# A change to a kernel

A Trainium2 kernel in raw Bass. Each change is traced through the code before it is run; then its result is given, and at the end why.

## The inputs

From the reference program:

~~~python
D_MODEL = 1024
BATCH = 1
SEQ = 128
DEPTH = 2
DEC_BATCH = 1
DEC_SEQ = 512
PAST_LEN = 128
GRID_W = 64
BLOCK = 128
A_HEADS = 8
A_KV_HEADS = 2
A_HEAD_DIM = 64
WINDOW = 128
B_HEADS = 4
B_DK = 128
B_DV = 128
CHUNK = 64
SHORT_CONV = 3
C_HEADS = 8
C_Q_LORA = 384
C_KV_LORA = 256
C_NOPE = 128
C_ROPE = 64
C_V = 128
D_FF = 2816
FFN_CONV = 3
ROPE_BASE = 10000.0
EPS = 1e-6
N_MOD = 6
A_Q = A_HEADS * A_HEAD_DIM
A_KV = A_KV_HEADS * A_HEAD_DIM
B_QK = B_HEADS * B_DK
B_VW = B_HEADS * B_DV
B_CONV_CH = 2 * B_QK + B_VW
EVEN_IN = A_Q + 2 * A_KV + B_CONV_CH + B_VW + 4 * B_HEADS
EVEN_OUT = A_Q + B_VW
ODD_IN = C_Q_LORA + C_KV_LORA + C_ROPE
kernel_name = "hybrid_diffusion_prefix_trunk_step"
~~~

The reference program's inputs, by name, type and shape:

~~~text
x_prompt: float32 [1, 128, 1024]
x_sample: float32 [1, 512, 1024]
cache_attn_k: float32 [1, 1, 128, 2, 64]
cache_attn_v: float32 [1, 1, 128, 2, 64]
state_delta_fwd: float32 [1, 1, 4, 128, 128]
state_delta_bwd: float32 [1, 1, 4, 128, 128]
cache_mla_ckv: float32 [1, 1, 128, 256]
cache_mla_kpe: float32 [1, 1, 128, 64]
c: float32 [1, 1024]
c_ctx: float32 [1024]
w_mod: float32 [2, 1024, 6144]
b_mod: float32 [2, 6144]
norm_pre: float32 [2, 2, 1024]
norm_post: float32 [2, 2, 1024]
ffn_w_up: float32 [2, 1024, 5632]
ffn_conv: float32 [2, 3, 5632]
ffn_w_down: float32 [2, 2816, 1024]
ev_w_in: float32 [1, 1024, 2832]
ev_conv: float32 [1, 3, 1536]
ev_a_log: float32 [1, 2, 4]
ev_dt_bias: float32 [1, 2, 4]
ev_sink: float32 [1, 8]
ev_out_norm: float32 [1, 128]
ev_w_out: float32 [1, 1024, 1024]
od_w_in: float32 [1, 1024, 704]
od_q_norm: float32 [1, 384]
od_kv_norm: float32 [1, 256]
od_w_q_up: float32 [1, 384, 1536]
od_w_kv_up: float32 [1, 256, 2048]
od_w_out: float32 [1, 1024, 1024]
~~~

## The kernel

This version passes the check below. Parts that the changes do not touch are left out, as marked.

~~~python
from contextlib import ExitStack
import numpy as np
import concourse.bass as bass
from concourse import mybir
ALU = mybir.AluOpType
ACT = mybir.ActivationFunctionType
AX_X = mybir.AxisListType.X
F32 = mybir.dt.float32
F32R = mybir.dt.float32r
P = 128
D = 1024
KD = D // P
PROMPT, SAMPLE, PAST = 128, 512, 128
P0, S0 = 1, 130
TW = 644
HW = TW // 2
CONDS = ((0, P0, P0 + PROMPT), (1, S0, S0 + SAMPLE))
TILES = [P0] + [S0 + P * t for t in range(SAMPLE // P)]
NT = len(TILES)
GRID_W = 64
A_HEADS, A_HD = 8, 64
A_Q, A_KV = 512, 128
B_HEADS = 4
C_HEADS, C_Q, C_KV, C_NOPE, C_ROPE, C_V = 8, 384, 256, 128, 64, 128
D_FF = 2816
FCH = D_FF // P
FH = FCH // 2
EPS = 1e-6
BIG = 1e30
LEVELS = 7
KMAX = FH
V_C, V_PRE, V_POST, V_ECONV, V_QN, V_KVN, V_ON = 0, 16, 48, 80, 116, 119, 121
# ... lines 33 to 40 stand in the diff
    row, col = i[:, None], i[None, :]
    out = np.zeros((P, N_CONST, P), np.float32)
    out[:, C_ID] = row == col
# ... lines 44 to 52 left out
    ang = np.concatenate([(t // GRID_W).astype(np.float32)[:, None] * inv,
                          (t % GRID_W).astype(np.float32)[:, None] * inv], axis=-1)
    cos, sin = np.cos(ang), np.sin(ang)
# ... lines 56 to 65 stand in the diff
        out[:, C_LEVEL + lv] = -low.astype(np.float32)
        out[:, C_LEVEL + LEVELS + lv] = -low.T.astype(np.float32)
# ... lines 68 to 79 left out
def build(nc, a, outs):
# ... lines 81 to 90 left out
    def S(name):
        if name not in sems:
            sems[name] = stack.enter_context(nc.semaphore(name))
        return sems[name]
# ... lines 95 to 99 left out
        before = NORMS[:[name for name, _, _ in NORMS].index(tag)]
# ... lines 101 to 110 left out
    def both(kind, c, n):
        return S(kind), 2 * n - 1 + c
# ... lines 113 to 116 left out
    def region(n):
        o = at[0]
        at[0] += al(n)
        return o
    def place(name, shape, off, dt=F32):
        return nc.alloc_sbuf_tensor_at(name, [P] + shape, dt, offset=BASE + 4 * off)
    R_X = region(KD * TW)
    R_H = region(2 * KD * TW)
    R_G = region(2 * al(FH * TW))
    R_F = region(KD * TW)
    R_RAW = region(2 * KMAX * P)
# ... lines 128 to 134 stand in the diff
    R_SC = region(48)
    R_T = region(6 * al(TW))
# ... lines 137 to 141 left out
    Gl = place("g_lo", [FH, TW], R_G + al(FH * TW), F32R)
    F = place("f_t", [KD, TW], R_F)
    RAW = [place(f"w_raw{s}", [KMAX, P], R_RAW + s * KMAX * P) for s in range(2)]
# ... lines 145 to 151 stand in the diff
    PG = [[place(f"post_gain{l}{i}", [16], R_MOD + 256 + 16 * (2 * l + i)) for i in range(2)] for l in range(2)]
    EPSC = place("eps", [8], R_EPS)
# ... lines 154 to 158 left out
    TN = [tslot("scaled0", 4), tslot("scaled1", 5)]
    U = [tslot("u0", 0), tslot("u1", 1)]
# ... lines 161 to 167 stand in the diff
    SCE = place("silu_e", [16], R_SC + 16)
    SCR = place("silu_r", [16], R_SC + 32)
    QA = place("qa_ka_va", [6, TW], R_G)
    QKV = place("qkv_b", [12, TW], R_G + 6 * TW)
    SG = place("silu_gate", [4, TW], R_G + 18 * TW)
    AB = tslot("ab_rows", 4)
    KTOK = place("k_tok", [NT, 4, P], R_F)
# ... lines 175 to 185 left out
    BETA = gate("beta", NT * 8)
    GC = gate("decay_sum", NT * 8)
    GT = gate("decay_total", NT * 8)
    EB = gate("beta_decay", NT * 8)
    EK = gate("key_decay", NT * 8)
    DTB = gate("dt_bias_b", 8)
    EAL = gate("neg_exp_a_log", 8)
    ELC = [gate(f"tile_decay{c}", 4) for c in range(2)]
    def hslot(name, i, dt=F32):
        return place(name, [4, P], R_H + 512 * i, dt)
# ... lines 196 to 213 stand in the diff
    ASM = place("attn_small", [256], R_T + 3072)
    OA = [place(f"o_attn{s}", [512], R_F + 512 * s) for s in range(2)]
    KW = PAST + TW
    AKT = [place(f"k_attn{g}", [KW], R_F + 1024 + g * al(KW)) for g in range(2)]
# ... lines 218 to 228 left out
    CQ = gslot("cq", [3, TW])
    CKV = gslot("ckv", [2, KW])
# ... lines 231 to 234 left out
    KPT = gslot("kpe_two", [KW])
# ... lines 236 to 244 left out
    CSM = place("c_small", [256], R_T + 2560)
    ROT = place("rotated", [512], R_T + 2816)
    PS = stack.enter_context(nc.psum_tensor("ps", [P, 8 * 512], F32))
    def bank(b, n=512, p=P):
        return PS[0:p, b * 512:b * 512 + n]
# ... lines 250 to 253 left out
    def const(c, n=1):
        return CT[:, c, :] if n == 1 else CT[:, c:c + n, :]
    IDENT, ONES = const(C_ID), const(C_ONES)
# ... lines 257 to 278 left out
    def tile_of(r, c):
        return 0 if r == NT - 1 else (1 + r if c == 0 else NT - 1 - r)
    ATT = list(range(1, NT)) + [0]
    def att_local(t):
        return (128, 256) if t == 0 else (128 if t == 1 else 0, 384 if t == NT - 1 else 512)
    def att_tiles(t):
# ... lines 285 to 290 stand in the diff
        return m[:, j, :] if isinstance(j, int) else m[:, bass.ds(j, 1), :].rearrange("p o c -> p (o c)")
    def vcol(base, j):
        return VC[:, base + j:base + j + 1] if isinstance(j, int) else VC[:, bass.ds(j + base, 1)]
    def q4(ap):
        return ap.rearrange("p (h c) -> p h c", c=P)
# ... lines 296 to 299 left out
    def att_copy_a(act, u):
        t, h = ALLU[u]
        c0, c1 = att_local(t)
# ... lines 303 to 312 left out
    with stack:
        block = stack.enter_context(nc.Block())
        @block.sync
        def _(sp):
# ... lines 317 to 319 left out
            def load(n, src, slot=None, k=None):
# ... lines 321 to 323 left out
                sp.dma_start(RAW[slot][:, 0:k, 0:src.shape[-1]], src).then_inc(w_landed[slot], 16)
            def load_two(n, srcs):
                raw_free(n)
                for r in range(2):
# ... lines 328 to 334 stand in the diff
            rows(VR[0], V_POST, a["norm_post"].rearrange("l i (k p) -> (l i k) p", p=P))
# ... lines 336 to 343 left out
            rows(VR[3], 8, a["b_mod"].rearrange("l (m p) -> (l m) p", p=P))
# ... lines 345 to 365 stand in the diff
            for c, name in enumerate(("state_delta_fwd", "state_delta_bwd")):
                sp.dma_start(ST[c][:, :, :], a[name][0, 0].rearrange("h k v -> k h v")).then_inc(S("side_landed"), 16)
            sp.wait_ge(S("l2_done"), 8)
# ... lines 369 to 377 left out
            sp.dma_start(AV[:, NT, :], a["cache_attn_v"][0, 0].rearrange("t g d -> t (g d)")).then_inc(S("side_landed"), 16)
            sp.dma_start(SNK[:, :], a["ev_sink"].broadcast_to([P, 8])).then_inc(S("side_landed"), 16)
            sp.wait_ge(S("k_out_rows"), 1)
# ... lines 381 to 386 stand in the diff
                for half in range(2):
                    n0, j0 = N0_FFN[l] + half * (2 * FH + KD), half * FH
# ... lines 389 to 423 left out
            for t in range(NT):
                sp.wait_ge(S("y_rows_a"), t + 1)
                sp.wait_ge(S("y_rows_v"), t + 1)
                dst = y_prompt[0] if t == 0 else y_sample[0, (t - 1) * P:t * P, :]
# ... lines 428 to 430 left out
        def _(pool):
# ... lines 432 to 437 left out
            def zero_gaps(sem, *matrices):
                for x in matrices:
                    pool.memset(x[:, :, 0:1], 0.0)
                    pool.memset(x[:, :, P0 + PROMPT:S0], 0.0)
                    last = pool.memset(x[:, :, S0 + SAMPLE:TW], 0.0)
# ... lines 443 to 448 stand in the diff
            for n in range(N0_EVEN_IN, N0_EVEN_IN + 23):
                lo(n + 2)
                if n == 2:
                    pool.wait_ge(S("x_turned"), 2 * NT)
                    pool.memset(QKV[:, :, 0:1], 0.0)
# ... lines 454 to 470 stand in the diff
            for n in range(N0_EVEN_OUT, N0_EVEN_OUT + 8):
                lo(n + 2)
            def ffn(l):
# ... lines 474 to 480 left out
                for half in range(2):
                    n0 = N0_FFN[l] + half * (2 * FH + KD)
                    c0 = FH * (2 * l + half)
# ... lines 484 to 504 left out
        def _(act):
# ... lines 506 to 524 left out
            def pre_norm(tag, l, i, ready):
                squares(tag, lambda k: X[:, k, :], ready, KD)
                rstd(tag, D)
                for k in range(KD):
                    for q, c0, c1 in CONDS:
                        act.wait_ge(*of("scaled", tag, 2 * k + q + 1))
                        col = 2 * (3 * i * 8 + k) + q
# ... lines 532 to 538 left out
            act.activation(SCE[:, :], VC[:, 0:16], ACT.Exp, scale=-1.0).then_inc(S("exp_c"), 1)
            for t in range(NT):
# ... lines 541 to 548 stand in the diff
            act.wait_ge(S("eps_set"), 1)
# ... lines 550 to 600 left out
            for t in range(NT):
                act.wait_ge(S("kv_turned"), 2 * t + 1)
                act.activation(KTOK[:, t, :, :], bank(4 + 2 * (t % 2)).rearrange("p (h c) -> p h c", c=P), ACT.Copy
                               ).then_inc(S("k_tok"), 1)
# ... lines 605 to 640 stand in the diff
                act.wait_ge(S("od_gaps"), 1)
# ... lines 642 to 803 left out
        def _(dve):
            steps = {}
            def step(ins, signal="dve_step"):
                steps[signal] = steps.get(signal, 0) + 1
                ins.then_inc(S(signal), 1)
                dve.wait_ge(S(signal), steps[signal])
# ... lines 810 to 836 left out
            def post_norm(tag, l, i):
                sums(tag, KD)
                dve.wait_ge(*of("rstd", tag, 1))
                for k in range(KD + 1):
                    if k < KD:
                        for q, c0, c1 in CONDS:
                            if k >= 2:
                                dve.wait_ge(*of("x", tag, 2 * (k - 2) + q + 1))
                            dve.scalar_tensor_tensor(TN[k % 2][:, c0:c1], F[:, k, c0:c1],
                                                     PG[l][i][:, 2 * k + q:2 * k + q + 1], RST[:, c0:c1],
                                                     ALU.mult, ALU.mult).then_inc(S("norm_delta"), 1)
                    if k >= 1:
                        for q, c0, c1 in CONDS:
# ... lines 850 to 870 stand in the diff
            dve.wait_ge(S("vec_turned"), 4)
            dve.tensor_copy(VC[:, 0:122], bank(4, 122)).then_inc(S("vec_cols"), 1)
            dve.tensor_copy(VC[:, 128:488], PS[:, 4 * 512 + 128:4 * 512 + 488]).then_inc(S("vec_cols"), 1)
# ... lines 874 to 876 left out
            dve.tensor_tensor(SCX[:, :], SCR[:, :], VC[:, 0:16], ALU.mult).then_inc(S("silu_c"), 1)
            for t in range(NT):
# ... lines 879 to 887 stand in the diff
                dve.wait_ge(*evacuated(6 + c))
                dve.scalar_tensor_tensor(y[:, 1:643], u[:, 0:642], VC[:, V_ECONV + c:V_ECONV + c + 1], y[:, 1:643],
                                         ALU.mult, ALU.add).then_inc(S("e_conv"), 1)
# ... lines 891 to 914 left out
                dve.tensor_copy(VTOK[:, t, :, :], q4(bank(5 + 2 * (t % 2)))).then_inc(S("v_tok"), 1)
            dve.wait_ge(S("decay_cols"), 1)
            for d in range(2):
                dve.tensor_copy(gates(GC)[:, :, d, :], PS[:, 20 * d:20 * d + 20].rearrange("p (t h) -> p t h", h=4))
            step(dve.tensor_copy(GT[:, :], PS[:, 40:80]))
# ... lines 920 to 989 stand in the diff
                    dve.wait_ge(*both("os_done", c, r + 1))
# ... lines 991 to 997 left out
                        dve.tensor_copy(ST[c][:, :, :], q4(bank(4 * c + 2))).then_inc(S("state_done"), 1)
                    dst = OD[:, :, T0:T0 + P]
                    first = r < 2 or (r == NT - 1 and c == 0)
# ... lines 1001 to 1056 left out
            for u, (t, h) in enumerate(ALLU):
                s = u % 2
                c0, c1 = att_local(t)
# ... lines 1060 to 1069 left out
                if h == 4 and t != ATT[0]:
                    att_lo(ATT.index(t) - 1)
# ... lines 1072 to 1077 stand in the diff
                    dve.tensor_copy(halves(F[:, m, :]), pair(2 * ((n0 + m) % 2))).then_inc(evac_v, 1)
            def ffn(l):
                for half in range(2):
                    n0 = N0_FFN[l] + half * (2 * FH + KD)
                    c0 = FH * (2 * l + half)
                    v0 = V_FCONV + 3 * l * 2 * FCH + half * FH
# ... lines 1084 to 1181 left out
        def _(pe):
# ... lines 1183 to 1206 left out
            def norm_stat(tag):
                pe.wait_ge(*of("sum", tag, CHUNKS[tag]))
# ... lines 1209 to 1226 stand in the diff
                turn(PS[:, 4 * 512 + 128 * b:4 * 512 + 128 * b + n], VR[b][0:n, :], n).then_inc(S("vec_turned"), 1)
            pe.wait_ge(S("x_landed"), 16 * NT)
            for t in range(NT):
                for part, sem in ((0, "x_evac_a"), (1, "x_evac_v")):
                    if t:
                        pe.wait_ge(S(sem), t)
                    for k in range(4):
# ... lines 1234 to 1245 stand in the diff
                proj(n, H)
# ... lines 1247 to 1254 stand in the diff
            pe.wait_ge(*of("ln", "l2", 8))
            for t in range(NT):
                turn(PS[:, 6 * 512 + 16 * t:6 * 512 + 16 * t + 16], AB[0:16, TILES[t]:TILES[t] + P], 16).then_inc(S("ab_turned"), 1)
# ... lines 1258 to 1260 left out
                for kind, sem in ((1, "k_tok"), (2, "v_tok")):
# ... lines 1262 to 1269 left out
            pe.matmul(PS[:, 20:40], const(C_TRIL), gates(G)[:, :, 1, :], start=True, stop=True)
            pe.matmul(PS[:, 40:80], ONES, G[:, :], start=True, stop=True).then_inc(S("decay_cols"), 1)
# ... lines 1272 to 1278 stand in the diff
            for r in range(NT):
                n0 = LEVELS * r
                for c in range(2):
                    t = tile_of(r, c)
                    T0 = TILES[t]
# ... lines 1284 to 1286 left out
                    for h in range(4):
                        g0 = 8 * t + 4 * c + h
# ... lines 1289 to 1345 stand in the diff
                        pe.wait_ge(*both("w_written", c, r + 1))
# ... lines 1347 to 1349 left out
                for c in range(2):
# ... lines 1351 to 1356 stand in the diff
                        pe.matmul(hb(4 * c + 1, h), VB[c][:, h, :], DQ[c][:, h, :], start=(r == NT - 1), stop=True)
# ... lines 1358 to 1418 left out
            for u in range(len(ALLU) + 2):
# ... lines 1420 to 1423 left out
                if u >= 2:
# ... lines 1425 to 1430 stand in the diff
            pe.wait_ge(S("on_lo"), 1)
# ... lines 1432 to 1434 left out
            def ffn(l, tag):
# ... lines 1436 to 1438 left out
                for half in range(2):
                    n0 = N0_FFN[l] + half * (2 * FH + KD)
# ... lines 1441 to 1572 left out
def kernel(**inputs):
# ... lines 1574 to 1578 left out
    ins = {name: nc.dram_tensor(f"in_{name}", v.shape, mybir.dt.from_np(v.dtype), kind="ExternalInput").ap()
# ... lines 1580 to 1584 left out
~~~

## The check

Each version is built for the chip and then run in the instruction-level simulator with its race detector on. The run must end, and the outputs must be finite and agree with the reference within bounds. A version can fail by a data race, a semaphore race, a deadlock, NaN or inf, wrong values, a read of memory that it has not written, or a refusal by the build. The simulator fills memory that was never written with NaN and refuses most reads of bytes that still belong to an earlier tile. The race detector takes semaphore waits and drains, with what follows from them, as order. Queue order serves between TensorE's matmuls and transposes, except in the row-tile case below; on another engine it does not order a compute instruction's write after an earlier compute instruction's read, whatever the distance. It also counts as data races, when nothing orders them, two engines on one PSUM bank and 32-partition quadrant, reads included; two matmuls from different row tiles of one tiling mode into one bank and quadrant; and two Pool instructions in which different Q7 cores both read or both write the same 16 partitions, the cores being counted from each operand's start partition. A wait on an engine's compute instruction covers its earlier compute instructions. Most reads of SBUF or PSUM bytes last written under another tensor's name are refused, padding included.

## Change 1, to the kernel above

~~~diff
--- before.py
+++ after.py
@@ -33,8 +33,7 @@
 V_FCONV, V_BMOD = 128, 392
 (C_ID, C_ONES, C_SWAP, C_TRIU, C_TRIL) = range(5)
 C_AMASK, C_COS, C_SIN = 5, 9, 13
-C_BL, C_BU, C_NBL, C_NBU = 17, 18, 19, 20
-C_LEVEL = 21
+C_LEVEL = 17
 N_CONST = C_LEVEL + 2 * LEVELS
 def shape_constants():
     i = np.arange(P)
@@ -56,10 +55,6 @@
     sign = np.where((i // 32) % 2 == 0, -1.0, 1.0).astype(np.float32)
     out[:, C_COS:C_COS + 4] = cos[:, i % 32].T.reshape(P, 4, P)
     out[:, C_SIN:C_SIN + 4] = (sin[:, i % 32].T * sign[:, None]).reshape(P, 4, P)
-    out[:, C_BL] = np.where(row > col, 0.0, BIG)
-    out[:, C_BU] = np.where(row < col, 0.0, BIG)
-    out[:, C_NBL] = np.where(row >= col, 0.0, -BIG)
-    out[:, C_NBU] = np.where(row <= col, 0.0, -BIG)
     for lv in range(LEVELS):
         s = 1 << lv
         low = ((row // s) % 2 == 1) & (col // s == row // s - 1)
@@ -128,7 +123,6 @@
     R_W = region(4 * KMAX * P)
     R_CONST = region(17 * P)
     R_DC = region((N_CONST - 17) * P)
-    R_I4 = region(4 * P)
     R_VC = region(512)
     R_MOD = region(2 * 96 + 4 * 16 + 4 * 16)
     R_EPS = region(8)
@@ -145,7 +139,6 @@
     WH = [place(f"w_hi{s}", [KMAX, P], R_W + s * KMAX * P, F32R) for s in range(2)]
     WL = [place(f"w_lo{s}", [KMAX, P], R_W + (2 + s) * KMAX * P, F32R) for s in range(2)]
     CT = place("consts", [N_CONST, P], R_CONST)
-    I4 = place("ident_r", [4, P], R_I4, F32R)
     VC = place("vec_cols", [512], R_VC)
     MOD = [place(f"mod{l}", [96], R_MOD + 96 * l) for l in range(2)]
     PA = [[place(f"pre_gain{l}{i}", [16], R_MOD + 192 + 16 * (2 * l + i)) for i in range(2)] for l in range(2)]
@@ -161,7 +154,7 @@
     Y = [tslot("conv0", 2), tslot("conv1", 3)]
     SILU_A = tslot("silu_a", 4)
     GP = tslot("gated", 5)
-    MW = [place(f"w_mod_raw{s}", [KD, P], R_F + s * KD * P) for s in range(4)]
+    MWS = [place("w_shift", [KD, D], R_H), place("w_scale", [KD, D], R_G + NT * D)]
     XR = [place(f"x_rows{t}", [D], R_G + D * t) for t in range(NT)]
     VR = [place(f"vec_rows{b}", [P], R_T + P * b) for b in range(4)]
     SCX = place("silu_c", [16], R_SC)
@@ -196,18 +189,18 @@
     DA = [hslot(f"d_a{c}", 9 * c + 0) for c in range(2)]
     DQ = [hslot(f"d_qk{c}", 9 * c + 1) for c in range(2)]
     QG = [hslot(f"q_decay{c}", 9 * c + 2) for c in range(2)]
-    BS = [hslot(f"level_b{c}", 9 * c + 3, F32R) for c in range(2)]
-    KBE = [hslot(f"k_beta_decay{c}", 9 * c + 3) for c in range(2)]
-    ZS = [hslot(f"level_z{c}", 9 * c + 4, F32R) for c in range(2)]
-    VB = [hslot(f"v_beta{c}", 9 * c + 4) for c in range(2)]
-    TS = [hslot(f"t_inv{c}", 9 * c + 5, F32R) for c in range(2)]
+    BS = [[hslot(f"level_b{c}{x}", 9 * c + (3, 7)[x]) for x in range(2)] for c in range(2)]
+    VB = [hslot(f"v_beta{c}", 9 * c + 3) for c in range(2)]
+    KBE = [hslot(f"k_beta_decay{c}", 9 * c + 7) for c in range(2)]
+    ZS = [hslot(f"level_z{c}", 9 * c + 4) for c in range(2)]
+    TS = [hslot(f"t_inv{c}", 9 * c + 5) for c in range(2)]
     UU = [hslot(f"u_tok{c}", 9 * c + 5) for c in range(2)]
-    RS = [hslot(f"r_inv{c}", 9 * c + 6, F32R) for c in range(2)]
+    RS = [hslot(f"r_inv{c}", 9 * c + 6) for c in range(2)]
     WT = [hslot(f"w_t{c}", 9 * c + 6) for c in range(2)]
-    RF = [hslot(f"r_fine{c}", 9 * c + 7) for c in range(2)]
     KL = [hslot(f"k_state{c}", 9 * c + 8) for c in range(2)]
     ST = [hslot(f"state{c}", 18 + c) for c in range(2)]
     OD = place("o_delta", [4, TW], R_G + 14 * TW)
+    MW = [place(f"w_mod_raw{s}", [KD, P], R_G + 6 * TW + s * KD * P) for s in range(4)]
     SM = [place(f"scores{s}", [512], R_T + 512 * s) for s in range(2)]
     PR = [place(f"probs{s}", [512], R_T + 1024 + 512 * s) for s in range(2)]
     PT = [place(f"probs_t{s}", [512], R_T + 2048 + 512 * s) for s in range(2)]
@@ -285,6 +278,15 @@
         if t == 0:
             return [(128, 0)]
         return ([(0, t - 1)] if t > 1 else []) + [(128, t), (256, NT)] + ([(384, t + 1)] if t < NT - 1 else [])
+    def cols(m, s, odd):
+        return m[:, :, :].rearrange("p h (b two s) -> p (h b) two s", two=2, s=s)[:, :, odd, :]
+    def cols1(m, h, s, odd):
+        return m[:, h, :].rearrange("p (b two s) -> p b two s", two=2, s=s)[:, :, odd, :]
+    def compact(b, s, h=None):
+        ap = bank(b, 256) if h is None else PS[:, b * 512 + 64 * h:b * 512 + 64 * h + 64]
+        return ap.rearrange("p (b s) -> p b s", s=s)
+    def per_head(m, g0):
+        return m[:, g0:g0 + 4].unsqueeze(2).broadcast_to([P, 4, P])
     ALLU = [(t, h) for t in ATT for h in range(A_HEADS)]
     ODDU = [(h, t) for h in range(C_HEADS) for t in ATT]
     def row(m, j):
@@ -328,7 +330,8 @@
                     sp.dma_start(RAW[n % 2][:, 0:BL[n][1], 64 * r:64 * r + 64], srcs[r]).then_inc(w_landed[n % 2], 16)
             def rows(dst, r0, src):
                 sp.dma_start(dst[r0:r0 + src.shape[0], :], src).then_inc(S("vec_landed"), 16)
-            sp.dma_start(CT[:, :, :], a["consts"].rearrange("p (c n) -> p c n", n=P)).then_inc(S("consts_landed"), 16)
+            consts = a["consts"].rearrange("p (c n) -> p c n", n=P)
+            sp.dma_start(CT[:, 0:C_LEVEL, :], consts[:, 0:C_LEVEL, :]).then_inc(S("consts_landed"), 16)
             rows(VR[0], V_C, a["c_ctx"].rearrange("(k p) -> k p", p=P))
             rows(VR[0], V_C + 8, a["c"].rearrange("b (k p) -> (b k) p", p=P))
             rows(VR[0], V_PRE, a["norm_pre"].rearrange("l i (k p) -> (l i k) p", p=P))
@@ -345,21 +348,18 @@
             for t in range(NT):
                 src = a["x_prompt"][0] if t == 0 else a["x_sample"][0, (t - 1) * P:t * P, :]
                 sp.dma_start(XR[t][:, :], src).then_inc(S("x_landed"), 16)
-            for l in range(2):
-                wm = a["w_mod"][l].rearrange("(k p) m -> p k m", p=P)
-                for s in range(4):
-                    if l:
-                        sp.wait_ge(S("mod_block_done"), 48 * l + s - 3)
-                    sp.dma_start(MW[s][:, :, :], wm[:, :, P * s:P * s + P]).then_inc(S(f"mod_landed{s}"), 16)
-                with sp.Fori(1, 12) as i:
-                    for s in range(4):
-                        sp.wait_ge(S("mod_block_done"), 4 * i + (48 * l + s - 3))
-                        sp.dma_start(MW[s][:, :, :], wm[:, :, bass.ds(i * 512 + P * s, P)]).then_inc(S(f"mod_landed{s}"), 16)
+            wm = [a["w_mod"][l].rearrange("(k p) m -> p k m", p=P) for l in range(2)]
+            for part in range(2):
+                for q in range(2):
+                    m0 = part * D + q * D // 2
+                    sp.dma_start(MWS[part][:, :, q * D // 2:(q + 1) * D // 2], wm[0][:, :, m0:m0 + D // 2]
+                                 ).then_inc(S("mod_first_landed"), 16)
             for c in range(4):
                 load_two(c, [ein_v[:, :, 64 * h:64 * h + 64] for h in (c, c + 4)])
             for c in range(4, 22):
                 load(c, ein_v[:, :, c * P:(c + 1) * P])
             load(22, ein_v[:, :, 22 * P:22 * P + 16])
+            sp.dma_start(CT[:, C_LEVEL:, :], consts[:, C_LEVEL:, :]).then_inc(S("consts_landed"), 16)
             for m in range(2):
                 load(N0_EVEN_OUT + m, eout_v[:, :, m * P:(m + 1) * P])
             sp.wait_ge(proj_done, N0_EVEN_IN + 23)
@@ -381,6 +381,18 @@
             sp.dma_start(new_k[0, 0].rearrange("t g d -> t (g d)"), AKO[:, :]).then_inc(S("out_written"), 16)
             sp.wait_ge(S("v_rows"), 1)
             sp.dma_start(new_v[0, 0].rearrange("t g d -> t (g d)"), AV[:, 0, :]).then_inc(S("out_written"), 16)
+            for l, first, count in ((0, 16, 8), (1, 0, 12)):
+                done = 16 + 32 * l
+                for s in range(4):
+                    if l:
+                        sp.wait_ge(S("mod_block_done"), done + s - 3)
+                    m0 = (first + s) * P
+                    sp.dma_start(MW[s][:, :, :], wm[l][:, :, m0:m0 + P]).then_inc(S(f"mod_landed{s}"), 16)
+                with sp.Fori(1, count) as i:
+                    for s in range(4):
+                        sp.wait_ge(S("mod_block_done"), 4 * i + (done + s - 3))
+                        sp.dma_start(MW[s][:, :, :], wm[l][:, :, bass.ds(i * 4 * P + (first + s) * P, P)]
+                                     ).then_inc(S(f"mod_landed{s}"), 16)
             for m in range(2, 8):
                 load(N0_EVEN_OUT + m, eout_v[:, :, m * P:(m + 1) * P])
             def ffn_loads(l):
@@ -443,6 +455,7 @@
                 last.then_inc(sem, 1)
             H2 = (Hh[:, :, :].bitcast(F32), Hl[:, :, :].bitcast(F32))
             pool.memset(EPSC[:, :], EPS).then_inc(S("eps_set"), 1)
+            pool.wait_ge(S("mod_block_done"), 16)
             zero_gaps(S("gap_zeroed_e"), *H2)
             lo(0)
             lo(1)
@@ -454,17 +467,43 @@
                     pool.memset(QKV[:, :, TW - 1:TW], 0.0).then_inc(S("qkv_edges"), 1)
             pool.wait_ge(S("kv_turned"), 2 * NT)
             zero_gaps(S("od_gaps"), OD[:, :, :])
+            pool.wait_ge(S("consts_landed"), 32)
             for r in range(NT):
-                for lv in range(LEVELS):
+                def level(lv):
                     for c in range(2):
                         if lv == 0:
                             pool.wait_ge(*both("a_ready", c, r + 1))
                             if r > 0:
+                                pool.wait_ge(*both("os_done", c, r))
+                        elif lv == 1:
+                            if r > 0:
                                 pool.wait_ge(*both("uw_done", c, r))
                         else:
-                            pool.wait_ge(*both("z_done", c, LEVELS * r + lv))
+                            pool.wait_ge(*both("z_done", c, LEVELS * r + lv - 1))
+                            if lv == 2:
+                                pool.wait_ge(*both("t_written", c, (LEVELS - 1) * r + 1))
                         mask = CT[:, C_LEVEL + LEVELS * c + lv:C_LEVEL + LEVELS * c + lv + 1, :].broadcast_to([P, 4, P])
-                        pool.tensor_tensor(BS[c][:, :, :], DA[c][:, :, :], mask, ALU.mult).then_inc(S("level_ready"), 1)
+                        pool.tensor_tensor(BS[c][lv % 2][:, :, :], DA[c][:, :, :], mask, ALU.mult).then_inc(S("level_ready"), 1)
+                level(0)
+                level(1)
+                for c in range(2):
+                    mask = CT[:, (C_TRIU, C_TRIL)[c]:(C_TRIU, C_TRIL)[c] + 1, :].broadcast_to([P, 4, P])
+                    pool.tensor_tensor(DQ[c][:, :, :], DQ[c][:, :, :], mask, ALU.mult).then_inc(S("decay_masked"), 1)
+                level(2)
+                if r == 0:
+                    pool.wait_ge(S("k_tok"), NT)
+                    pool.wait_ge(S("gates_ready"), 1)
+                for c in range(2):
+                    t = tile_of(r, c)
+                    pool.tensor_tensor(KL[c][:, :, :], KTOK[:, t, :, :], per_head(EK, 8 * t + 4 * c), ALU.mult
+                                       ).then_inc(S("kl_ready"), 1)
+                for lv in range(3, LEVELS):
+                    level(lv)
+                for c in range(2):
+                    t = tile_of(r, c)
+                    pool.wait_ge(*both("z_done", c, LEVELS * r + LEVELS - 1))
+                    pool.tensor_tensor(KBE[c][:, :, :], KTOK[:, t, :, :], per_head(EB, 8 * t + 4 * c), ALU.mult
+                                       ).then_inc(S("kb_ready"), 1)
             for c in range(2):
                 pool.wait_ge(*both("o_done", c, NT))
             zero_gaps(S("o_attn_gaps"), *(x[:, 0:4, :] for x in H2))
@@ -541,8 +580,6 @@
                 act.wait_ge(S("x_turned"), 2 * t + 1)
                 act.activation(X[:, 0:4, TILES[t]:TILES[t] + P], bank(6).rearrange("p (k c) -> p k c", c=P),
                                ACT.Copy).then_inc(S("x_evac_a"), 1)
-            for q in range(4):
-                act.activation(I4[:, q, :], IDENT, ACT.Copy).then_inc(S("ident_r"), 1)
             act.wait_ge(S("mod_ready"), 1)
             act.wait_ge(S("x_evac_a"), NT)
             act.wait_ge(S("x_evac_v"), NT)
@@ -605,36 +642,31 @@
             act.wait_ge(S("decay_sums"), 1)
             act.activation(EB[:, :], GC[:, :], ACT.Exp).then_inc(S("gate_exp"), 1)
             act.activation(EK[:, :], GT[:, :], ACT.Exp).then_inc(S("gate_exp"), 1)
+            act.wait_ge(S("v_tok"), NT)
+            act.wait_ge(S("gates_ready"), 1)
             for r in range(NT):
                 for c in range(2):
-                    t = tile_of(r, c)
-                    act.wait_ge(S("d_args"), 4 * r + 2 * c + 2)
+                    act.wait_ge(*both("d_args", c, r + 1))
+                    act.activation(DQ[c][:, :, :], DQ[c][:, :, :], ACT.Abs).then_inc(S("d_abs"), 1)
                     if r > 0:
                         act.wait_ge(*both("os_done", c, r))
                     act.activation(QG[c][:, :, :], q4(bank(4 * c + 2)), ACT.Exp).then_inc(S("eg"), 1)
-                    act.activation(DA[c][:, :, :], DA[c][:, :, :], ACT.Exp, scale=-1.0).then_inc(S("d_exp"), 1)
-                    act.activation(DQ[c][:, :, :], DQ[c][:, :, :], ACT.Exp).then_inc(S("d_exp"), 1)
-                for lv in range(LEVELS):
-                    n = LEVELS * r + lv
+                    act.wait_ge(*both("d_abs", c, r + 1))
+                    act.activation(DQ[c][:, :, :], DQ[c][:, :, :], ACT.Exp, scale=-1.0).then_inc(S("d_exp"), 1)
+                for lv in range(1, LEVELS):
                     for c in range(2):
-                        act.wait_ge(*both("z_done", c, n + 1))
+                        act.wait_ge(*both("z_done", c, LEVELS * r + lv + 1))
                         act.activation(ZS[c][:, :, :], q4(bank(4 * c)), ACT.Copy).then_inc(S("z_written"), 1)
-                    for c in range(2):
-                        act.wait_ge(*both("tr_done", c, n + 1))
-                        act.activation(TS[c][:, :, :], q4(bank(4 * c + 2)), ACT.Copy).then_inc(S("t_written"), 1)
                 for c in range(2):
                     t = tile_of(r, c)
                     g0 = 8 * t + 4 * c
-                    act.wait_ge(*both("e_written", c, r + 1))
-                    for h in range(4):
-                        act.activation(KBE[c][:, h, :], KTOK[:, t, h, :], ACT.Copy, scale=EB[:, g0 + h:g0 + h + 1])
-                    act.wait_ge(*both("re_done", c, r + 1))
                     for h in range(4):
                         last = act.activation(VB[c][:, h, :], VTOK[:, t, h, :], ACT.Copy, scale=BETA[:, g0 + h:g0 + h + 1])
-                    last.then_inc(S("vk_scaled"), 1)
-                for c in range(2):
-                    act.wait_ge(*both("uw_done", c, r + 1))
-                    act.activation(UU[c][:, :, :], q4(bank(4 * c + 2)), ACT.Copy).then_inc(S("u_written"), 1)
+                    last.then_inc(S("vb_ready"), 1)
+                if r < NT - 1:
+                    for c in range(2):
+                        act.wait_ge(*both("uw_done", c, r + 1))
+                        act.activation(UU[c][:, :, :], q4(bank(4 * c + 2)), ACT.Copy).then_inc(S("u_written"), 1)
             def on_square(h):
                 for c in range(2):
                     act.wait_ge(*both("o_done", c, NT))
@@ -850,21 +882,19 @@
                             dve.wait_ge(*of("delta", tag, 2 * (k - 1) + q + 1))
                             dve.tensor_tensor(X[:, k - 1, c0:c1], X[:, k - 1, c0:c1], TN[(k - 1) % 2][:, c0:c1], ALU.add
                                               ).then_inc(S("norm_x"), 1)
-            def mod_columns(l):
-                dve.wait_ge(S("mod_block_done"), 48 * (l + 1))
-                step(dve.tensor_tensor(MOD[l][:, :].rearrange("p (m q) -> p m q", q=2),
-                                       bank(5, 96).rearrange("p (m q) -> p m q", q=2),
-                                       VC[:, V_BMOD + 48 * l:V_BMOD + 48 * (l + 1)].unsqueeze(2).broadcast_to([P, 48, 2]),
+            def mod_columns(l, m0, m1, b, c0):
+                step(dve.tensor_tensor(MOD[l][:, 2 * m0:2 * m1].rearrange("p (m q) -> p m q", q=2),
+                                       PS[:, b * 512 + c0:b * 512 + c0 + 2 * (m1 - m0)].rearrange("p (m q) -> p m q", q=2),
+                                       VC[:, V_BMOD + 48 * l + m0:V_BMOD + 48 * l + m1].unsqueeze(2).broadcast_to([P, m1 - m0, 2]),
                                        ALU.add))
-                for i in range(2):
-                    for dst, vec, part, op in ((PA, V_PRE, 1, ALU.add), (PG, V_POST, 2, ALU.mult)):
-                        m0 = 2 * 8 * (3 * i + part)
-                        v0 = vec + (2 * l + i) * 8
-                        step(dve.scalar_tensor_tensor(
-                            dst[l][i][:, :].rearrange("p (k q) -> p k q", q=2),
-                            MOD[l][:, m0:m0 + 16].rearrange("p (k q) -> p k q", q=2), 1.0,
-                            VC[:, v0:v0 + 8].unsqueeze(2).broadcast_to([P, 8, 2]), op, ALU.mult),
-                            "mod_ready" if (i, part) == (1, 2) else "dve_step")
+            def gains(l, i, part, signal="dve_step"):
+                dst, vec, op = ((PA, V_PRE, ALU.add), (PG, V_POST, ALU.mult))[part - 1]
+                m0 = 2 * 8 * (3 * i + part)
+                v0 = vec + (2 * l + i) * 8
+                step(dve.scalar_tensor_tensor(
+                    dst[l][i][:, :].rearrange("p (k q) -> p k q", q=2),
+                    MOD[l][:, m0:m0 + 16].rearrange("p (k q) -> p k q", q=2), 1.0,
+                    VC[:, v0:v0 + 8].unsqueeze(2).broadcast_to([P, 8, 2]), op, ALU.mult), signal)
             dve.memset(X[:, :, 0:1], 0.0)
             dve.memset(X[:, :, P0 + PROMPT:S0], 0.0)
             dve.memset(X[:, :, S0 + SAMPLE:TW], 0.0)
@@ -879,9 +909,10 @@
                 dve.wait_ge(S("x_turned"), 2 * t + 2)
                 dve.tensor_copy(X[:, 4:8, TILES[t]:TILES[t] + P], q4(bank(7))).then_inc(S("x_evac_v"), 1)
             dve.wait_ge(S("eps_set"), 1)
-            mod_columns(0)
+            dve.wait_ge(S("mod_block_done"), 16)
+            mod_columns(0, 0, 16, 5, 0)
+            gains(0, 0, 1, "mod_ready")
             pre_norm("pre00", 0, 0)
-            mod_columns(1)
             for c in range(12):
                 y, u = Y[c % 2], U[c % 2]
                 dve.wait_ge(S("e_u"), c + 1)
@@ -920,70 +951,66 @@
             step(dve.tensor_tensor(GT[:, :], GT[:, :], GC[:, :], ALU.subtract), "decay_sums")
             dve.wait_ge(S("gate_exp"), 2)
             step(dve.tensor_tensor(EB[:, :], EB[:, :], BETA[:, :], ALU.mult), "gates_ready")
+            ident4 = CT[:, C_ID:C_ID + 1, :].broadcast_to([P, 4, P])
             for r in range(NT):
-                n0 = LEVELS * r
+                n0, t0 = LEVELS * r, (LEVELS - 1) * r
                 for c in range(2):
-                    t = tile_of(r, c)
-                    g0 = 8 * t + 4 * c
+                    g0 = 8 * tile_of(r, c) + 4 * c
                     dve.wait_ge(*both("gc_row", c, r + 1))
                     if r > 0:
                         dve.wait_ge(*both("os_done", c, r))
-                    for dst, op, m in ((DA, ALU.max, (C_BL, C_BU)[c]), (DQ, ALU.min, (C_NBU, C_NBL)[c])):
-                        for h in range(4):
-                            last = dve.scalar_tensor_tensor(dst[c][:, h, :], PS[:, (4 * c + 2) * 512 + P * h:(4 * c + 2) * 512 + P * h + P],
-                                                            GC[:, g0 + h:g0 + h + 1], const(m), ALU.subtract, op)
-                        last.then_inc(S("d_args"), 1)
+                    dve.tensor_tensor(DQ[c][:, :, :], q4(bank(4 * c + 2)), per_head(GC, g0), ALU.subtract).then_inc(S("d_args"), 1)
                 for c in range(2):
-                    t = tile_of(r, c)
-                    g0 = 8 * t + 4 * c
-                    dve.wait_ge(S("d_exp"), 4 * r + 2 * c + 1)
-                    dve.wait_ge(*both("kq_done", c, r + 1))
+                    g0 = 8 * tile_of(r, c) + 4 * c
+                    dve.wait_ge(*both("d_exp", c, r + 1))
+                    dve.wait_ge(*both("kk_done", c, r + 1))
+                    if r > 0:
+                        dve.wait_ge(*both("level_ready", c, n0))
                     for h in range(4):
                         last = dve.scalar_tensor_tensor(DA[c][:, h, :], PS[:, 4 * c * 512 + P * h:4 * c * 512 + P * h + P],
-                                                        BETA[:, g0 + h:g0 + h + 1], DA[c][:, h, :], ALU.mult, ALU.mult)
+                                                        BETA[:, g0 + h:g0 + h + 1], DQ[c][:, h, :], ALU.mult, ALU.mult)
                     last.then_inc(S("a_ready"), 1)
                 for c in range(2):
-                    t = tile_of(r, c)
-                    g0 = 8 * t + 4 * c
-                    T0 = TILES[t]
-                    dve.wait_ge(S("d_exp"), 4 * r + 2 * c + 2)
-                    dve.tensor_tensor(DQ[c][:, :, :], q4(bank(4 * c + 1)), DQ[c][:, :, :], ALU.mult).then_inc(S("qk_ready"), 1)
-                    dve.wait_ge(*both("eg", c, r + 1))
-                    col = P - 1 if c == 0 else 0
-                    if r > 0:
-                        dve.wait_ge(*both("state_done", c, r))
-                    step(dve.tensor_copy(ELC[c][:, :].unsqueeze(2), QG[c][:, :, col:col + 1]))
-                    dve.tensor_tensor(QG[c][:, :, :], QG[c][:, :, :], QKV[:, 0:4, T0:T0 + P], ALU.mult).then_inc(S("q_ready"), 1)
-                    for h in range(4):
-                        last = dve.tensor_scalar(KL[c][:, h, :], KTOK[:, t, h, :], EK[:, g0 + h:g0 + h + 1], None, ALU.mult)
-                    last.then_inc(S("kl_ready"), 1)
-                for lv in range(LEVELS):
+                    dve.wait_ge(*both("level_ready", c, n0 + 1))
+                    dve.tensor_tensor(TS[c][:, :, :], BS[c][0][:, :, :], ident4, ALU.add).then_inc(S("t_written"), 1)
+                    dve.wait_ge(*both("z_done", c, n0 + 1))
+                    dve.tensor_tensor(RS[c][:, :, :], q4(bank(4 * c)), ident4, ALU.add).then_inc(S("r_written"), 1)
+                for lv in range(1, LEVELS):
+                    s = 1 << lv
                     for c in range(2):
-                        dve.wait_ge(*both("tr_done", c, n0 + lv + 1))
-                        dve.tensor_copy(RS[c][:, :, :], q4(bank(4 * c + 3))).then_inc(S("r_written"), 1)
-                for c in range(2):
-                    dve.wait_ge(*both("r_written", c, n0 + LEVELS))
-                    dve.tensor_tensor(KBE[c][:, :, :], I4[:, :, :].bitcast(F32), RS[c][:, :, :].bitcast(F32), ALU.subtract
-                                      ).then_inc(S("i_minus_r"), 1)
-                for c in range(2):
-                    dve.wait_ge(*both("i_minus_r", c, r + 1))
-                    dve.wait_ge(*both("ar_done", c, r + 1))
-                    dve.tensor_tensor(ZS[c][:, :, :], KBE[c][:, :, :], q4(bank(4 * c)), ALU.subtract).then_inc(S("e_written"), 1)
-                for c in range(2):
-                    dve.wait_ge(*both("re_done", c, r + 1))
-                    dve.tensor_tensor(RF[c][:, :, :], RS[c][:, :, :].bitcast(F32), q4(bank(4 * c + 1)), ALU.add
-                                      ).then_inc(S("r_fine"), 1)
+                        dve.wait_ge(*both("tr_done", c, t0 + lv))
+                        dve.wait_ge(*both("r_written", c, n0 + lv))
+                        dve.tensor_tensor(cols(RS[c], s, 1 - c), cols(RS[c], s, 1 - c), compact(4 * c + 3, s), ALU.add
+                                          ).then_inc(S("r_written"), 1)
+                        if lv < LEVELS - 1:
+                            dve.wait_ge(*both("t_written", c, t0 + lv))
+                            dve.tensor_tensor(cols(TS[c], s, c), cols(TS[c], s, c), compact(4 * c + 2, s), ALU.add
+                                              ).then_inc(S("t_written"), 1)
+                    if lv == 1:
+                        for c in range(2):
+                            T0 = TILES[tile_of(r, c)]
+                            dve.wait_ge(*both("decay_masked", c, r + 1))
+                            dve.wait_ge(*both("kq_done", c, r + 1))
+                            dve.tensor_tensor(DQ[c][:, :, :], q4(bank(4 * c + 1)), DQ[c][:, :, :], ALU.mult
+                                              ).then_inc(S("qk_ready"), 1)
+                            dve.wait_ge(*both("eg", c, r + 1))
+                            col = P - 1 if c == 0 else 0
+                            if r > 0:
+                                dve.wait_ge(*both("state_done", c, r))
+                            step(dve.tensor_copy(ELC[c][:, :].unsqueeze(2), QG[c][:, :, col:col + 1]))
+                            dve.tensor_tensor(QG[c][:, :, :], QG[c][:, :, :], QKV[:, 0:4, T0:T0 + P], ALU.mult
+                                              ).then_inc(S("q_ready"), 1)
                 for c in range(2):
                     dve.wait_ge(*both("uw_done", c, r + 1))
-                    dve.wait_ge(*both("r_fine", c, r + 1))
-                    dve.tensor_copy(WT[c][:, :, :], q4(bank(4 * c + 3))).then_inc(S("w_written"), 1)
+                    if r < NT - 1:
+                        dve.tensor_copy(WT[c][:, :, :], q4(bank(4 * c + 3))).then_inc(S("w_written"), 1)
                 for c in range(2):
-                    dve.wait_ge(*both("u_written", c, r + 1))
                     if r < NT - 1:
                         dve.wait_ge(*both("ws_done", c, r + 1))
+                        dve.wait_ge(*both("u_written", c, r + 1))
                         dve.tensor_tensor(VB[c][:, :, :], UU[c][:, :, :], q4(bank(4 * c)), ALU.subtract).then_inc(S("v_new"), 1)
                     else:
-                        dve.tensor_copy(VB[c][:, :, :], UU[c][:, :, :]).then_inc(S("v_new"), 1)
+                        dve.tensor_copy(VB[c][:, :, :], q4(bank(4 * c + 2))).then_inc(S("v_new"), 1)
                 for c in range(2):
                     t = tile_of(r, c)
                     T0 = TILES[t]
@@ -1072,6 +1099,14 @@
             att_scale(len(ALLU) - 2)
             att_scale(len(ALLU) - 1)
             att_lo(NT - 1)
+            dve.wait_ge(S("mod_block_done"), 96)
+            mod_columns(0, 16, 48, 7, 0)
+            mod_columns(1, 0, 48, 7, 64)
+            for l in range(2):
+                for i in range(2):
+                    if (l, i) != (0, 0):
+                        gains(l, i, 1)
+                    gains(l, i, 2)
             def out_evac(n0):
                 for m in range(8):
                     dve.wait_ge(proj_done, n0 + m + 1)
@@ -1209,18 +1244,10 @@
                 stat(S("norm_stat"), ACC)
             def turn(out, src, rows=P):
                 return pe.transpose(out, src, IDENT[0:rows, 0:rows])
-            def mods(l):
-                if l:
-                    pe.wait_ge(S("mod_ready"), l)
-                else:
-                    pe.wait_ge(S("silu_c"), 1)
-                with pe.Fori(0, 12) as i:
-                    for s in range(4):
-                        pe.wait_ge(S(f"mod_landed{s}"), 16 * i + (192 * l + 16))
-                        for k in range(KD):
-                            last = pe.matmul(PS[:, bass.ds(i * 8 + (5 * 512 + 2 * s), 2)], MW[s][:, k, :], SCX[:, k:16:8],
-                                             start=(k == 0), stop=(k == KD - 1))
-                        last.then_inc(S("mod_block_done"), 1)
+            def mod_block(w, c, out):
+                for k in range(KD):
+                    last = pe.matmul(PS[:, out:out + 2], w[:, k, c:c + P], SCX[:, k:16:8], start=(k == 0), stop=(k == KD - 1))
+                last.then_inc(S("mod_block_done"), 1)
             pe.wait_ge(S("consts_landed"), 16)
             pe.wait_ge(S("vec_landed"), 16 * 12)
             for b, n in enumerate((122, 128, 128, 104)):
@@ -1234,12 +1261,14 @@
                         last = turn(PS[:, (6 + part) * 512 + P * k:(6 + part) * 512 + P * k + P],
                                     XR[t][:, (4 * part + k) * P:(4 * part + k + 1) * P])
                     last.then_inc(S("x_turned"), 1)
-            mods(0)
+            pe.wait_ge(S("silu_c"), 1)
+            pe.wait_ge(S("mod_first_landed"), 64)
+            for j in range(16):
+                mod_block(MWS[j // 8], P * (j % 8), 5 * 512 + 2 * j)
             H = (Hh, Hl)
             pe.wait_ge(S("mod_ready"), 1)
             norm_stat("pre00")
             pe.wait_ge(*of("rstd", "pre00", 1))
-            mods(1)
             pe.wait_ge(S("gap_zeroed_e"), 1)
             pe.wait_ge(*of("hl", "pre00", 2 * KD))
             for n in range(23):
@@ -1247,8 +1276,6 @@
             for c in range(8):
                 if c >= 2:
                     pe.wait_ge(*of("ln", "l2", c - 1))
-                elif c == 0:
-                    pe.wait_ge(S("mod_ready"), 2)
                 pe.wait_ge(*of("sq", "l2", c + 1))
                 stat(S("norm_stat"), SQ[c % 2], 4 + 2 * (c % 2))
             pe.wait_ge(*evacuated(22))
@@ -1272,7 +1299,6 @@
             pe.wait_ge(S("gates_ready"), 1)
             pe.wait_ge(S("k_tok"), NT)
             pe.wait_ge(S("v_tok"), NT)
-            pe.wait_ge(S("ident_r"), 4)
             pe.wait_ge(S("side_landed"), 64)
             def hb(b, h):
                 return PS[:, b * 512 + P * h:b * 512 + P * h + P]
@@ -1289,57 +1315,52 @@
                         last = pe.matmul(hb(4 * c + 2, h), G[:, g0:g0 + 1].broadcast_to([P, P]),
                                          const((C_TRIU, C_TRIL)[c]), start=True, stop=True)
                     last.then_inc(S("gc_row"), 1)
+                for c in range(2):
+                    T0 = TILES[tile_of(r, c)]
                     for h in range(4):
                         kt = QKV[:, 4 + h, T0:T0 + P]
-                        pe.matmul(hb(4 * c, h), kt, kt, start=True, stop=True)
+                        last = pe.matmul(hb(4 * c, h), kt, kt, start=True, stop=True)
+                    last.then_inc(S("kk_done"), 1)
+                for c in range(2):
+                    T0 = TILES[tile_of(r, c)]
                     for h in range(4):
                         last = pe.matmul(hb(4 * c + 1, h), QKV[:, 4 + h, T0:T0 + P], QKV[:, h, T0:T0 + P], start=True, stop=True)
                     last.then_inc(S("kq_done"), 1)
+                t0 = (LEVELS - 1) * r
                 for lv in range(LEVELS):
-                    n = n0 + lv
+                    n, s = n0 + lv, 1 << lv
                     for c in range(2):
                         pe.wait_ge(*both("level_ready", c, n + 1))
-                        if lv == 0:
+                        if lv > 0:
+                            pe.wait_ge(*both("r_written", c, n))
+                        if lv > 1:
+                            pe.wait_ge(*both("z_written", c, t0 + lv - 1))
+                        for h in range(4):
+                            last = pe.matmul(hb(4 * c, h), BS[c][lv % 2][:, h, :], IDENT if lv == 0 else RS[c][:, h, :],
+                                             start=True, stop=True)
+                        last.then_inc(S("z_done"), 1)
+                    if lv == 0:
+                        continue
+                    for c in range(2):
+                        pe.wait_ge(*both("z_written", c, t0 + lv))
+                        pe.wait_ge(*both("t_written", c, t0 + lv))
+                        if lv == 1:
                             pe.wait_ge(*both("eg", c, r + 1))
-                            for b in (2, 3):
-                                pe.matmul(bank(4 * c + b), I4[:, 0, :], I4[:, :, :].rearrange("p q c -> p (q c)"), start=True,
-                                          stop=False, skip_group_check=True)
-                        else:
-                            pe.wait_ge(*both("r_written", c, n))
-                            pe.wait_ge(*both("z_written", c, n))
                         for h in range(4):
-                            rs = I4[:, h, :] if lv == 0 else RS[c][:, h, :]
-                            last = pe.matmul(hb(4 * c, h), BS[c][:, h, :], rs, start=True, stop=True)
-                        last.then_inc(S("z_done"), 1)
-                    for c in range(2):
-                        pe.wait_ge(*both("z_written", c, n + 1))
-                        if lv > 0:
-                            pe.wait_ge(*both("t_written", c, n))
-                        for h in range(4):
-                            ts = I4[:, h, :] if lv == 0 else TS[c][:, h, :]
-                            pe.matmul(hb(4 * c + 2, h), ZS[c][:, h, :], ts, start=False, stop=(lv == LEVELS - 1),
-                                      skip_group_check=True)
-                            last = pe.matmul(hb(4 * c + 3, h), ts, ZS[c][:, h, :], start=False, stop=(lv == LEVELS - 1),
-                                             skip_group_check=True)
+                            last = pe.matmul(compact(4 * c + 3, s, h), TS[c][:, h, :], cols1(ZS[c], h, s, 1 - c), start=True, stop=True)
+                        if lv < LEVELS - 1:
+                            for h in range(4):
+                                last = pe.matmul(compact(4 * c + 2, s, h), ZS[c][:, h, :], cols1(TS[c], h, s, c), start=True, stop=True)
                         last.then_inc(S("tr_done"), 1)
                 for c in range(2):
                     pe.wait_ge(*both("r_written", c, n0 + LEVELS))
+                    pe.wait_ge(*both("kb_ready", c, r + 1))
+                    if r < NT - 1:
+                        for h in range(4):
+                            pe.matmul(hb(4 * c + 3, h), KBE[c][:, h, :], RS[c][:, h, :], start=True, stop=True)
+                    pe.wait_ge(*both("vb_ready", c, r + 1))
                     for h in range(4):
-                        last = pe.matmul(hb(4 * c, h), DA[c][:, h, :], RS[c][:, h, :].bitcast(F32), start=True, stop=True)
-                    last.then_inc(S("ar_done"), 1)
-                for c in range(2):
-                    pe.wait_ge(*both("e_written", c, r + 1))
-                    pe.wait_ge(*both("t_written", c, n0 + LEVELS))
-                    pe.wait_ge(*both("qk_ready", c, r + 1))
-                    for h in range(4):
-                        last = pe.matmul(hb(4 * c + 1, h), TS[c][:, h, :], ZS[c][:, h, :], start=True, stop=True)
-                    last.then_inc(S("re_done"), 1)
-                for c in range(2):
-                    pe.wait_ge(*both("r_fine", c, r + 1))
-                    pe.wait_ge(*both("vk_scaled", c, r + 1))
-                    for h in range(4):
-                        pe.matmul(hb(4 * c + 2, h), RF[c][:, h, :], VB[c][:, h, :], start=True, stop=True)
-                        last = pe.matmul(hb(4 * c + 3, h), KBE[c][:, h, :], RF[c][:, h, :], start=True, stop=True)
+                        last = pe.matmul(hb(4 * c + 2, h), RS[c][:, h, :], VB[c][:, h, :], start=True, stop=True)
                     last.then_inc(S("uw_done"), 1)
                 if r < NT - 1:
                     for c in range(2):
@@ -1351,6 +1372,7 @@
                     pe.wait_ge(*both("v_new", c, r + 1))
                     pe.wait_ge(*both("q_ready", c, r + 1))
                     pe.wait_ge(*both("kl_ready", c, r + 1))
+                    pe.wait_ge(*both("qk_ready", c, r + 1))
                     for h in range(4):
                         if r < NT - 1:
                             pe.matmul(hb(4 * c + 1, h), ST[c][:, h, :], QG[c][:, h, :], start=True, stop=False)
@@ -1425,6 +1447,9 @@
                     att_values(u - 2)
                 if u % 8 == 3 and u > 8:
                     att_out(u // 8 - 1)
+                for j in range(2 * u, min(2 * u + 2, 80)):
+                    pe.wait_ge(S(f"mod_landed{j % 4}"), 16 * (j // 4 + 1))
+                    mod_block(MW[j % 4], 0, 7 * 512 + 2 * j)
             att_out(NT - 1)
             pe.wait_ge(S("oa_hi"), NT)
             pe.wait_ge(S("oa_lo"), NT)
~~~

### Trace

1. Hunks in order:
- Constants: the four BIG masks go, `C_LEVEL = 17`.
- `R_I4` and `I4` removed. `MW` moves to `R_G + 6 * TW`, and new `MWS` sits on `R_H` and `R_G + NT * D`.
- Delta slots: `BS` is doubled (slots 3, 7), with `VB` on 3 and `KBE` on 7. `RF` goes and the rest become fp32.
- Helpers `cols`, `cols1`, `compact`, `per_head`.
- SP: constants load in two DMAs, the first 16 modulation blocks early, the other 80 after `v_rows`.
- Pool: gap wait, level loop, DQ mask, KL, KBE.
- ACT: Abs/Exp, ZS, VB, UU.
- DVE: modulation split, inverse updates.
- PE: `mod_block`, compact products, modulation blocks inside attention.

2. Early modulation. `MWS[0]` takes 8*1024 = 8192 floats of R_H's 10304. `MWS[1]` runs 5120..13312 in R_G (14176), clear of `XR`, which ends at 5120. PE waits `mod_first_landed` 64, the full sum of four DMAs. Do Pool's gap and QKV memsets overwrite weights still being read? `pool.wait_ge(S("mod_block_done"), 16)` precedes both, and each block's increment is on its last matmul. Bank 5 columns 0..31 are read by DVE after 16, and PE's next phase waits `mod_ready` 1. `gains(0, 0, 1, ...)` takes columns 16..31, the scale part. Closed.

3. Split constants. The second DMA raises `consts_landed` to 32; only levels 17..30 come with it, and Pool waits 32 before masks. Can its increments satisfy PE's earlier wait of 16? The second DMA is issued after `load(22)`, whose slot must have been recycled many times through projections that PE runs after that wait. The bodies of `raw_free` and `lo` are left out, but the recycling fits the two-slot names. `CT` still spans `R_CONST` plus `R_DC`: 17 + 14 = 31 planes.

4. Decay, r = 0. DVE writes DQ from bank 4c+2 and raises `d_args` to 1, 2. ACT waits `both("d_args", c, 1)`, takes Abs, reads the bank for QG, then waits its own `d_abs` before Exp. Bank 4c+2 therefore never has both readers at once. DA is built from the unmasked exponential; the level masks then select triangles. Pool masks DQ after `a_ready` of both chains, so DVE's read of DQ is finished. DVE multiplies by kq after `decay_masked`. exp(-|d|) equals the old value on the triangles that were kept, as the gates give monotone decay.

5. BS slots. Level 0 at r > 0 waits `os_done` r, which ends PE's read of VB in slot 3. Level 1 waits `uw_done` r, which ends the KBE read in slot 7. Level 2 waits `z_done` n0+1 and `t_written` t0+1, so PE and DVE have both read level 0. Level 5 waits z of level 3; level 6, z of level 4. KBE waits `z_done` n0+6, which is level 5, the last in slot 7. VB follows ACT's wait for `z_done` n0+7, which is level 6, the last in slot 3. Each increment arrives c = 0 then c = 1, matching 2n-1+c.

6. Counts. `r_written`: 1 + 6 = 7 per chain and round. `t_written`: 1 + 5 = 6, so level 6 waits t0+6, the last. `z_written`: 6, for levels 1..6. In round 4 the waits reach n0+7 = 35 and t0+6 = 30. All agree with `LEVELS * r` and `(LEVELS - 1) * r`.

7. PSUM of the inverse. Bank 4c: kk is read before `a_ready`, hence before `level_ready`; z0 is read by DVE before `r_written`; z1 onwards by ACT before `z_written`, awaited when lv > 1. Bank 4c+2: level 1 waits `eg`, and later levels wait `t_written`. Bank 4c+3: the next z waits `r_written`. Bank 4c+1: os waits `qk_ready`. No two engines meet.

8. Algebra and shapes. T gains T·B·T, R gains R·Bᵀ·R. For c = 0, B has odd rows and even columns, so T changes even columns (index c) and R odd columns (1-c), as coded; c = 1 mirrors it. At s = 2 `cols` gives 128 groups of 2, and `compact` 256 columns as 128 by 2. At s = 64 both give 4 by 64. Matmul output is 64 columns per head in one bank, operands all fp32.

9. Aliases TS/UU and RS/WT. UU is written after `uw_done`, past PE's last TS read. DVE reads UU, and its next-round TS write needs its own read ordered: `v_new` leads to PE and to `os_done`, which DVE awaits. WT is read by the ws products, earlier on PE than `os_done`. DA's next write waits `level_ready` n0, Pool's last read. KL is rewritten behind level 0's `os_done`. In the last round WT and UU are skipped and DVE copies bank 4c+2; PE's ws part is skipped too.

10. Late modulation. `MW` covers 3864..7960 in R_G, over QKV rows 0..6, below OD at 9016. Could the DMA land while delta reads QKV? SP issues it after `k_out_rows` and `v_rows`. Their producers are left out; `AKT` overlies `KTOK`, which places the K preparation after delta. Slot reuse: i = 1, s = 0 waits 17, which is j = 0 in slot 0; for l = 1 the first wait is 45, which is j = 28, slot 0. Totals 16 + 32 + 48 = 96. PE's u = 0..39 gives j = 0..79, with `mod_landed3` ending at 320 = 16*20.

11. Does SP starve anyone by holding `EVEN_OUT` blocks 2..7 until late? Those feed the projection after attention; Pool's o-gap memset comes before its `lo(n + 2)` there. PE's modulation needs only SP. No cycle shows. Bank 7 columns 0..159: l = 0 uses 0..63, l = 1 64..159, read by DVE after 96. The attention banks are left out, so no conflict can be shown; out projections use pairs 0 and 2.

12. Forecast: no printed line yields a fault. The riskiest new access is the `MW` DMA over QKV, ordered by `sp.wait_ge(S("v_rows"), 1)`, with the bank 7 accumulation next. Both lean on left-out lines but look consistent, so a pass is expected.

Verdict before the run: it passes the check (chance of passing: 77 in 100).

### Result

The version passed the check.

## Why change 1 passed

A near version failed with a data race:

~~~text
RaceCondition: Single-core race (core 0)
WRITE(level_b00_125) without proper synchronization with prior op READ(level_b00_125) which is DVE instruction #123, but this WRITE is only synchronized with DVE instructions through #122.
Prior Instruction I-3988 : DVE TensorTensor wait:S[level_ready]>=1 out=[dt.float32@t_inv0_135_set:[[512, 128], [1, 512]]] in=[dt.float32@level_b00_125_set:[[512, 128], [1, 512]], dt.float32@consts_61_set:[[3968, 128], [0, 4], [1, 128]]] op=AluOpType.add  update:S[t_written]++1
[cut]
~~~

From that version to this one:

~~~diff
--- before.py
+++ after.py
@@ -481,4 +481,6 @@
                         else:
                             pool.wait_ge(*both("z_done", c, LEVELS * r + lv - 1))
+                            if lv == 2:
+                                pool.wait_ge(*both("t_written", c, (LEVELS - 1) * r + 1))
                         mask = CT[:, C_LEVEL + LEVELS * c + lv:C_LEVEL + LEVELS * c + lv + 1, :].broadcast_to([P, 4, P])
                         pool.tensor_tensor(BS[c][lv % 2][:, :, :], DA[c][:, :, :], mask, ALU.mult).then_inc(S("level_ready"), 1)
~~~

The easiest place to break is reuse of the two level buffers. `BS[c][lv % 2]` sends levels 0 and 2 to the same buffer, and level 0 has two readers on different engines. PE reads it for the first `z_done`. DVE reads it in `dve.tensor_tensor(TS[c][:, :, :], BS[c][0][:, :, :], ident4, ALU.add)`.

`pool.wait_ge(*both("z_done", c, LEVELS * r + lv - 1))` covers only PE. The DVE read needs the extra lines `if lv == 2:` and `pool.wait_ge(*both("t_written", c, (LEVELS - 1) * r + 1))`. That count is the one the TS add raises.

The near version lacks exactly these lines. Its message names a write to `level_b00_125`, ordered only through DVE instruction #122, against the read by #123: I-3988, the add that writes `t_inv0_135_set` and updates `t_written`. The printed part of the message does not name the writer. Only Pool writes `BS`, the read waits `level_ready` 1, which is chain 0 in the first round, and the added wait stands before Pool's level 2 product, so that product is the writer.

Later levels need only `z_done`, because DVE reads `BS` at level 0 alone. The deciding rule is in the message: a write must be synchronized with an earlier read by another engine. Whether a chip run of the near version would show wrong data is not run.

The trace in hindsight. The forecast was right. Step 5 decided it: level 2 waits `z_done` n0+1 and `t_written` t0+1, covering both readers of level 0. Its other counts recompute, as do step 6's 35 and 30 in round 4 and step 10's 17, 45, 96 and 320. Step 3 rested on the left-out `raw_free` and `lo`; step 10 on the left-out producers of `v_rows`; step 11 on attention banks not shown. The pass settles these doubts for the simulator's check only. Step 12 named the `MW` DMA as the riskiest access, while the near run shows that leaving out the two lines of the `t_written` wait makes a fault in the level buffers.

To carry over. When a change alternates two buffers so that a producer runs ahead, list every engine that reads each buffer and check that the rewrite waits for all of them; in the near version a wait on the matmul's semaphore left the vector engine's read of level 0 uncovered.
